# A change to a kernel

A Trainium2 kernel in raw Bass. Each change is traced through the code before it is run; then its result is given, and at the end why.

## The inputs

From the reference program:

~~~python
D_MODEL = 1024
BATCH = 1
SEQ = 256
DEPTH = 2
CHUNK = 64
Q_BLOCK = 128
N_A_LAYERS = DEPTH // 2
N_B_LAYERS = DEPTH - N_A_LAYERS
CONV_WIDTH = 31
D_FF = 4 * D_MODEL
N_HEADS = 8
QK_NOPE_DIM = 128
QK_ROPE_DIM = 64
QK_HEAD_DIM = QK_NOPE_DIM + QK_ROPE_DIM
V_HEAD_DIM = 128
Q_LORA_RANK = 384
KV_LORA_RANK = 256
ROPE_BASE = 10000.0
RMS_EPS = 1e-6
LN_EPS = 1e-5
HEAD_DIM = 64
ROPE_DIM = HEAD_DIM // 4
ROPE_THETA = 500000.0
N_FOX_HEADS = 8
N_DSA_HEADS = 8
N_MOBA_HEADS = D_MODEL // HEAD_DIM
DSA_KV_RANK = 128
DSA_NOPE_DIM = HEAD_DIM - ROPE_DIM
DSA_V_DIM = HEAD_DIM
N_IDX_HEADS = 4
IDX_DIM = 64
DSA_TOPK_MAX = 256
MOBA_BLOCK = 256
MOBA_TOPB_MAX = 3
D_FF_2 = 2816
CONV_WIDTH_2 = 3
MOBA_Q_CHUNK = 16
EPS = 1e-6
N_EVEN = (DEPTH + 1) // 2
N_ODD = DEPTH // 2
FOX_WIDTH = N_FOX_HEADS * HEAD_DIM
DSA_WIDTH = N_DSA_HEADS * HEAD_DIM
EVEN_IN_DIM = sum(EVEN_SIZES)
ODD_IN_DIM = 3 * N_MOBA_HEADS * HEAD_DIM
_drawn_inputs = setup_inputs
def setup_inputs(seed=0):
    out = dict(first_inputs(seed))
    for name, value in second_inputs(seed + 1).items():
        if name != "x":
            out[name + "_2"] = value
    return out
def setup_inputs(seed=0):
    import zlib
    import numpy as np
    out = dict(_drawn_inputs(seed))
    spreads = {}
    factors = {'conv_b_pw1': 2.865,
     'conv_ln_b': 2.749,
     'mla_q_norm_g': 3.315,
     'attn_norm_2': 8.0,
     'ffn_norm_2': 8.0,
     'final_norm_2': 2.91,
     'b_fox_f_2': 5.232,
     'g_ckv_2': 8.0,
     'w_uk_2': 2.951,
     'conv_b_2': 8.0}
    for name, (base, spread) in spreads.items():
        noise = np.random.default_rng([zlib.crc32(name.encode()), seed]).standard_normal(out[name].shape)
        drawn = base * np.exp(spread * noise) if base else spread * noise
        out[name] = __import__('jax').numpy.asarray(drawn.astype(out[name].dtype))
    for name, factor in factors.items():
        out[name] = (out[name] * factor).astype(out[name].dtype)
    return out
~~~

## The kernel

This version passes the check below. Parts that the changes do not touch are left out, as marked.

~~~python
from contextlib import ExitStack
import numpy as np
import concourse.bass as bass
from concourse import mybir
P = 128
D = 1024
T = 256
DC = D // P
TT = T // P
D_FF = 4096
FC = D_FF // P
D_FF2 = 2816
# ... lines 13 to 21 left out
NOPE, ROPE = 128, 64
Q_RANK, KV_RANK = 384, 256
MOBA_HEADS = 16
HD = 64
ROPE2 = 16
IDX_HEADS = 4
TOPK = T // 4
CHUNK = 64
UNIT = 4096
HALF = UNIT // 2
SW = 256.0
SX = 4.0
SF = 1.0
INV = 1.0 / (SW * SX)
INVF = 1.0 / (SW * SF)
RMS_EPS = 1e-6
# ... lines 38 to 49 left out
STREAM = [("pw1", 4), ("pw2", 2), ("ff1_0", 8), ("ff2_0", 8), ("kv", 1), ("dq", 1), ("ukv", 1), ("uq", 2),
          ("wo", 2), ("ff1_1", 8), ("ff2_1", 8), ("even", 6), ("oute", 2), ("up_0", 11), ("down_0", 8),
          ("odd", 6), ("outo", 2), ("up_1", 11), ("down_1", 8)]
FIRST = {}
UNITS = 0
for _name, _n in STREAM:
# ... lines 56 to 62 stand in the diff
WHOLE, DOWN = (0, HALF), (0, DOWN_HALF)
def span_of(g):
    for layer in range(2):
        first = 2 * FIRST[f"down_{layer}"]
        if first <= g < first + 2 * dict(STREAM)[f"down_{layer}"]:
            return DOWN_HALF * (g % 2), DOWN_HALF
    return HALF * (g % 2), USED.get(g, HALF)
# ... lines 70 to 73 left out
FOX_PAIRS = HEADS // 2
QUARTER = HALF // 4
SPREAD = (1, 2 * FIRST["uq"] + 5, 2)
def spread(step, last):
# ... lines 78 to 85 stand in the diff
           ("final", DC), ("g_ckv", 1), ("taps2_0", TAPS2 * GC), ("taps2_1", TAPS2 * GC), ("b_cv_0", GC),
           ("b_cv_1", GC), ("b_fox", HEADS), ("w_uk2", 4 * P), ("w_uv2", HEADS * HD)]
VCOL = {}
VCOLS = 0
for _name, _n in VECTORS:
    VCOL[_name] = VCOLS
    VCOLS += _n
CONSTANTS = [("ident", P), ("ones", P), ("shares", P), ("rms_eps", 1), ("input_eps", 1), ("ln_eps", 1), ("mla_mask", SPAN),
             ("causal", SPAN), ("swap", P), ("swap2", P), ("cos", T), ("sin", T), ("upto", TT * T), ("pick", FOX_PAIRS), ("freq2", 1), ("sign2", 1)]
CCOL = {}
CCOLS = 0
for _name, _n in CONSTANTS:
    CCOL[_name] = CCOLS
    CCOLS += _n
NORMS = [("mix_pre_0", DC), ("mix_post_0", DC), ("ffn_pre_0", DC), ("ffn_post_0", DC), ("mix_pre_1", DC),
         ("kv_norm", KV_RANK // P), ("q_norm", Q_RANK // P), ("mix_post_1", DC), ("ffn_pre_1", DC),
         ("ffn_post_1", DC), ("attn_0", DC), ("g_ckv", 1), ("ffn2_0", DC), ("attn_1", DC), ("ffn2_1", DC),
         ("final", DC)]
NORM_AT = {}
NORM_CHUNKS = dict(NORMS)
for _i, (_name, _n) in enumerate(NORMS):
    NORM_AT[_name] = _i
def _starts(names):
    at, found = 0, {}
    for name in names:
# ... lines 111 to 116 stand in the diff
POSTS = ("mix_post_0", "ffn_post_0", "mix_post_1", "ffn_post_1")
SCALE_AT = _starts(["kv_norm", "q_norm", "g_ckv"])
SQUARE_AT = _starts(["mix_pre_0", "ffn_pre_0", "mix_pre_1", "kv_norm", "q_norm", "ffn_pre_1", "attn_0", "g_ckv", "ffn2_0",
                     "attn_1", "ffn2_1"])
BY_TOKEN = (*POSTS, "final")
ADDED_AT = {_name: (DC - 1) * _i for _i, _name in enumerate(BY_TOKEN)}
# ... lines 123 to 125 left out
SPLIT_AT = _starts(["mix_pre_0", "layer_norm", "ffn_pre_0", "mix_pre_1", "kv_norm", "q_norm", "ffn_pre_1", "attn_0",
                    "ffn2_0", "attn_1", "ffn2_1"])
def constants():
    c = np.zeros((P, CCOLS), np.float32)
    def put(name, value):
        value = np.asarray(value, np.float32)
        c[:value.shape[0], CCOL[name]:CCOL[name] + value.shape[1]] = value
# ... lines 133 to 143 left out
    swap = np.zeros((P, P))
# ... lines 145 to 168 left out
def conformer_mla_fox_dsa_moba_kernel(nc, w_stream, vec_dram, band_dram, const_dram, x_dram, pos_dram, out_dram):
    with ExitStack() as ctx:
        def sb(name, shape, dt=F32):
            return ctx.enter_context(nc.sbuf_tensor(name, shape, dt))
        def sem(name):
            return ctx.enter_context(nc.semaphore(name))
        staged = sb("staged", [P, 2, UNIT])
        w_hi = sb("w_hi", [P, 2, UNIT], F16)
        w_lo = sb("w_lo", [P, 2, UNIT], F16)
        vec = sb("vec", [P, VCOLS])
# ... lines 179 to 181 left out
        sq = sb("sq", [P, DC, T])
        xn = sb("xn", [P, DC, T])
        x_hi = sb("x_hi", [P, DC, T], F16)
        x_lo = sb("x_lo", [P, DC, T], F16)
        f_hi = sb("f_hi", [P, FC, T], F16)
        f_lo = sb("f_lo", [P, FC, T], F16)
        qT = sb("qT", [P, 12, T])
        kT = sb("kT", [P, 9, T])
        val = f_lo[:, FC // 2:, :].rearrange("p c t -> p (c t)").bitcast(F32).rearrange("p (t d) -> p t d", t=TT)
        stat = sb("stat", [P, 5, T])
        tmp = sb("tmp", [P, 4, T])
# ... lines 193 to 210 left out
        LATE_SCALE = stat[:, 2, :]
# ... lines 212 to 224 left out
        ps = ctx.enter_context(nc.psum_tensor("ps", [P, 8, 512], F32))
        STAT = ps[:, 7, 0:T]
        TOKEN_SUMS = ps[:, 6:8, 0]
        TOKEN_SCALE = ps[:, 5, 0:T]
        def v(name, i=0, n=1):
            return vec[:, VCOL[name] + i:VCOL[name] + i + n]
        def k(name, n=None):
            n = n or dict(CONSTANTS)[name]
            return cst[:, CCOL[name]:CCOL[name] + n]
# ... lines 234 to 236 left out
        landed = [[sem(f"landed_{i}_{e}") for e in range(2)] for i in range(2)]
        hi_split = sem("hi_split")
        lo_split = sem("lo_split")
        squared = sem("squared")
# ... lines 241 to 260 left out
        summed = sem("summed")
        inverted = sem("inverted")
        rooted = sem("rooted")
        scaled = sem("scaled")
        gains_scaled = sem("gains_scaled")
# ... lines 266 to 269 left out
        x_hi_ready = sem("x_hi_ready")
        x_lo_ready = sem("x_lo_ready")
# ... lines 272 to 275 left out
        product = {n: sem(f"{n}_product") for n, _ in STREAM}
        drained = {n: sem(f"{n}_drained") for n, _ in STREAM if n not in h_ready}
# ... lines 278 to 318 left out
        dots_relu = sem("dots_relu")
        dots_added = sem("dots_added")
        A = {s: sem(f"heads_{s}") for s in ("scores", "peak", "exp", "inv", "norm", "turn", "probsT", "out", "o_hi", "o_lo")}
        BEFORE = {"mla": (0, 0, 0), "even": (HEADS, HEADS, DC), "moba": (HEADS + DC, HEADS + 2 * DC, 2 * DC)}
# ... lines 323 to 330 stand in the diff
                    (qT[:, 8 + hd // 2, P * t:P * t + P], rope_keys[:, hd % 2, 0:n])]
        def mla_out(hd):
            return ps[:, (7, 3)[hd % 2], 0:T]
        MLA_SCALE = float(NOPE + ROPE) ** -0.5
        MLA_STEPS = HEADS + OUT_LAG + 1
        def pair_tile(p):
            return qT[:, 2 * p:2 * p + 2, :] if p < 6 else kT[:, 2 * (p - 6):2 * (p - 6) + 2, :]
# ... lines 338 to 355 left out
            return n if n < 3 else (n - 3) % 2
        ROPES = [(kT, 8), (qT, 8), (qT, 9), (qT, 10), (qT, 11)]
        ROPE_AT = {"mla": 0, "even": 5, "odd": 11}
# ... lines 359 to 364 stand in the diff
        block = ctx.enter_context(nc.Block())
        @block.sync
        def _(sp):
            for e in range(2):
                half = slice(DC // 2 * e, DC // 2 * e + DC // 2)
                sp.dma_start(h[:, half, :], x_dram[:, half, :]).then_inc((x_loaded, x_loaded_2)[e], 16)
                if not e:
                    small = VCOL["w_uk2"]
                    sp.dma_start(vec[:, 0:small], vec_dram[:, 0:small]).then_inc(gains_loaded, 16)
            for e in range(2):
                output = slice(D * e, D * e + D)
                sp.dma_start(staged[:, 0, output], w_stream[0, :, output]).then_inc((landed_early, landed[0][0])[e], 16)
            early = CCOL["mla_mask"]
            sp.dma_start(cst[:, 0:early], const_dram[:, 0:early]).then_inc(loaded, 16)
            sp.dma_start(staged[:, 0, HALF:], w_stream[0, :, HALF:]).then_inc(landed[0][1], 16)
            def load(u, s, e):
                at = slice(HALF * e, HALF * e + HALF)
                sp.dma_start(staged[:, s:s + 1, at], w_stream[bass.ds(u, 1), :, at].rearrange("u p n -> p u n")).then_inc(
# ... lines 383 to 413 left out
            def stream(first, end, columns):
                def unit(i, u, whole=False):
                    for e in range(2):
                        if not whole:
                            sp.wait_ge(lo_split, i * 4 + (2 * u - 3 + e))
                        elif e == 0:
                            sp.wait_ge(lo_split, 2 * u - 2)
                        at = slice(columns // 2 * e, columns // 2 * e + columns // 2)
                        sp.dma_start(staged[:, u % 2:u % 2 + 1, at],
                                     w_stream[bass.ds(i * 2 + u, 1), :, at].rearrange("u p n -> p u n")).then_inc(
                            landed[u % 2][e], 16)
# ... lines 425 to 445 left out
        def _(pe):
            def weights(s, o, n):
                return w_hi[:, s, o:o + n], w_lo[:, s, o:o + n]
            def features(out, s, o, kc, xh, xl, fresh=None):
                for c in range(kc):
                    if fresh:
                        fresh(c)
                    wh, wl = weights(s, o + P * c, P)
                    pe.matmul(out, wh, xh[:, c, :], start=(c == 0), stop=False)
                    pe.matmul(out, wh, xl[:, c, :], start=False, stop=False)
                    last = pe.matmul(out, wl, xh[:, c, :], start=False, stop=(c == kc - 1))
                return last
            def part(name, s, first, end, kc, xh, xl, c):
                for j in range(first, end):
                    out = ps[:, j, 0:T]
                    wh, wl = weights(s, (j * kc + c) * P, P)
# ... lines 462 to 466 left out
            def together(name, n, xh, xl, norm, squares=True):
                arrived(2 * FIRST[name] + (n - 1) // 2)
                for c in range(DC):
                    if squares and c:
                        add_square(norm, c - 1)
                    pe.wait_ge(x_hi_ready, SPLIT_AT[norm] + c + 1)
                    for j in range(n):
                        wh, wl = weights(FIRST[name] % 2, (j * DC + c) * P, P)
                        pe.matmul(ps[:, j, 0:T], wh, xh[:, c, :], start=(c == 0), stop=False)
                        pe.matmul(ps[:, j, 0:T], wl, xh[:, c, :], start=False, stop=False)
                    pe.wait_ge(x_lo_ready, SPLIT_AT[norm] + c + 1)
                    for j in range(n):
                        wh, wl = weights(FIRST[name] % 2, (j * DC + c) * P, P)
                        last = pe.matmul(ps[:, j, 0:T], wh, xl[:, c, :], start=False, stop=(c == DC - 1))
                        if c == DC - 1:
                            last.then_inc(product[name], 1)
            def rows(out, s, o, n, kc, xh, xl, t, fresh=None):
                for c in range(kc):
                    if fresh:
                        fresh(c)
                    wh, wl = weights(s, o + n * c, n)
# ... lines 488 to 492 left out
            def bank(name, n):
# ... lines 494 to 496 left out
            def arrived(g):
                pe.wait_ge(lo_split, g + 1)
# ... lines 499 to 536 left out
            def add_square(name, c):
                if c == 0:
                    pe.wait_ge(rooted, NORM_AT[name])
                pe.wait_ge(squared, SQUARE_AT[name] + c + 1)
                last = pe.matmul(STAT, k("ones"), sq[:, c, :], start=(c == 0), stop=(c == DC - 1))
                if c == DC - 1:
                    last.then_inc(summed, 1)
# ... lines 544 to 555 left out
            def columns(name):
                pe.wait_ge(inverted, NORM_AT[name] + 1)
                for t in range(TT):
                    last = pe.transpose(ps[:, 7, P * t:P * t + P], LATE_SCALE[:, P * t:P * t + P], k("ident"))
                last.then_inc(col_turned, 1)
            def linear(name, per_unit, xh, xl, fresh=None, done=0):
                u0 = FIRST[name]
                n = 0
                for u in range(u0, u0 + dict(STREAM)[name]):
                    for j in range(per_unit):
                        if n >= done:
                            if j in (0, (per_unit + 1) // 2) or n == done:
                                arrived(2 * u + (j >= (per_unit + 1) // 2))
                            features(ps[:, bank(name, n), 0:T], u % 2, j * DC * P, DC, xh, xl,
                                     fresh if n == 0 else None).then_inc(product[name], 1)
                        n += 1
            def swap(i):
                b, c = ROPES[i]
                if i >= 2:
                    pe.wait_ge(turned, i - 1)
                pe.matmul(ps[:, 4 + i % 2, 0:T], k("swap"), b[:, c, :], start=True, stop=True).then_inc(swapped, 1)
# ... lines 577 to 698 left out
            def second_gate(first, end):
                if first == 0:
                    pe.wait_ge(lo_split, 1)
                for c in range(first, end):
                    wh, wl = weights(u0 % 2, (DC + c) * P, P)
# ... lines 704 to 792 left out
            def mlp(layer):
                one, two = f"ff1_{layer}", f"ff2_{layer}"
                u0 = FIRST[one]
                def hidden_chunk(i, n):
                    s, j = n // 4, n % 4
                    if j % 2 == 0:
                        pe.wait_ge(lo_split, i * 4 + (2 * (u0 + s) + j // 2 + 1))
                    wait_from(pe, drained[one], i * 8 + (n + 1 - RING))
                    features(ps[:, n % RING, 0:T], (u0 + s) % 2, j * DC * P, DC, x_hi, x_lo).then_inc(product[one], 1)
# ... lines 802 to 809 left out
                pe.sem_inc(drained[two], 2)
                u0 = FIRST[two]
                with pe.Fori(0, dict(STREAM)[two] // 2) as i:
                    for s in range(2):
                        pe.wait_ge(lo_split, i * 4 + (2 * (u0 + s) + 2))
                        pe.wait_ge(drained[two], i * 2 + (s + 1))
                        features(ps[:, s, 0:T], (u0 + s) % 2, 0, FC, f_hi, f_lo,
                                 None if s else hidden(f_lo_ready[layer], FC)).then_inc(product[two], 1)
                sums(f"ffn_post_{layer}")
# ... lines 819 to 849 stand in the diff
                    b = bank("ukv", n)
                    for c in range(2):
                        o = HALF + D * c + 512 * half
                        wh, wl = weights(u % 2, o, 512)
                        xh, xl = (y[:, 8 + c, P * t:P * t + P] for y in (f_hi, f_lo))
                        pe.matmul(ps[:, b, :], xh, wh, start=(c == 0), stop=False)
                        pe.matmul(ps[:, b, :], xh, wl, start=False, stop=False)
                        last = pe.matmul(ps[:, b, :], xl, wh, start=False, stop=(c == 1))
                    last.then_inc(product["ukv"], 1)
                    n += 1
            u = FIRST["uq"]
            pe.wait_ge(x_lo_ready, SPLIT_AT["q_norm"] + Q_RANK // P)
            for j in range(12):
                if j in (0, 5, 10):
                    arrived(2 * u + (0, 1, 2)[(0, 5, 10).index(j)])
                if j < RING:
                    pe.wait_ge(drained["ukv"], 12 - RING + j + 1)
                b = bank("uq", j)
# ... lines 868 to 873 stand in the diff
                if j == 9:
                    pe.wait_ge(turned, 5)
                    pe.wait_ge(drained["uq"], 6)
                    attention(0, 2)
            attention(2, 3)
            pe.wait_ge(drained["uq"], 12)
            attention(3, behind="wo")
            linear("wo", 4, x_hi, x_lo, done=2)
# ... lines 882 to 888 left out
            def chunk(n, j, at, first=0, end=DC):
# ... lines 890 to 893 left out
                for c in range(first, end):
                    wh, wl = weights(u % 2, at + P * c, P)
# ... lines 896 to 900 left out
            def fox_values(t, first, end):
# ... lines 902 to 904 left out
                for c in range(first, end):
                    if c % (DC // 2) == 0:
                        arrived(2 * u + c // (DC // 2))
                    wh, wl = weights(u % 2, 512 * c, 512)
# ... lines 909 to 1035 left out
            def glu_mlp(layer):
                up, down = f"up_{layer}", f"down_{layer}"
                u0, units = FIRST[up], dict(STREAM)[up]
                def both_first():
                    arrived(2 * u0)
                    for c in range(DC):
                        pe.wait_ge(x_lo_ready, SPLIT_AT[f"ffn2_{layer}"] + c + 1)
                        for e in range(2):
                            wh, wl = weights(u0 % 2, (e * DC + c) * P, P)
# ... lines 1045 to 1051 left out
                def unit(i, s):
                    for j in range(2):
                        if isinstance(i, int) and i == s == j == 0:
                            both_first()
                            continue
                        pe.wait_ge(lo_split, i * 4 + (2 * (u0 + s) + j + 1))
                        n = 2 * s + j
                        sl = (u0 + s) % 2
                        wait_from(pe, drained[up], i * 4 + (n - 1))
                        features(ps[:, j, 0:T], sl, 2 * j * DC * P, DC, *g_in).then_inc(product[up], 1)
                        wait_from(pe, u_drained[layer], i * 4 + (n - 3))
                        features(ps[:, 2 + n, 0:T], sl, (2 * j + 1) * DC * P, DC, *g_in).then_inc(u_product[layer], 1)
# ... lines 1064 to 1089 left out
            def values(half, t, fresh=None):
                n, u = odd_values_at(half, t), u0 + ODD_VALUES[half]
                arrived(2 * u + 1)
                if n >= 3:
                    pe.wait_ge(drained["odd"], n - 1)
                rows(ps[:, odd_bank(n), :], u % 2, 0, 512, DC, x_hi, x_lo, t, fresh).then_inc(product["odd"], 1)
            def pair_product(p, which, first, end):
# ... lines 1097 to 1102 left out
                for c in range(first, end):
                    wh, wl = weights(u % 2, ((2 * (p % 2) + which) * DC + c) * P, P)
# ... lines 1105 to 1157 left out
            pe.wait_ge(rooted, NORM_AT["final"])
# ... lines 1159 to 1164 left out
            pe.wait_ge(last_squared, BY_TOKEN.index("final") + 1)
            for t in range(TT):
                last = pe.matmul(ps[:, 6 + t, 0:1], sq[:, DC - 1, P * t:P * t + P], k("ones", 1), start=False, stop=True)
            last.then_inc(summed, 1)
# ... lines 1169 to 1174 left out
        def _(act):
            def hi(g, s, at, n=HALF, o=None):
                o = HALF * (g % 2) if o is None else o
                act.wait_ge(landed[s][g % 2], at)
                act.activation(w_hi[:, s, o:o + n], staged[:, s, o:o + n], ACT.Copy, scale=SW).then_inc(hi_split, 1)
            def split(g):
# ... lines 1181 to 1186 stand in the diff
                ins = act.activation(w_hi[:, g // 2 % 2, o:o + QUARTER], staged[:, g // 2 % 2, o:o + QUARTER], ACT.Copy,
                                     scale=SW)
                if q == 3:
                    ins.then_inc(hi_split, 1)
            def squares(name, src, ready):
                for c in range(NORM_CHUNKS[name]):
                    ready(c)
                    act.activation(sq[:, c, :], src[:, c, :], ACT.Square).then_inc(squared, 1)
            def root(name):
                late = name in LATE
                act.wait_ge(summed, NORM_AT[name] + 1)
# ... lines 1198 to 1203 stand in the diff
                act.activation(by_token[:, 0:1], by_token[:, 11:12], ACT.Sqrt)
                act.wait_ge(ready, n)
                act.activation(sq[:, DC - 1, :], src, ACT.Square, bias=bias, scale=scale).then_inc(last_squared, 1)
            def begin(name, dst, ready, i, c, ahead=0, posted=None):
                if posted is None:
                    act.wait_ge(ready, i * 2 + (c + 1 + ahead))
                elif c:
                    act.wait_ge(ready, c)
# ... lines 1212 to 1222 stand in the diff
                act.activation(late_col[:], ps[:, 7, 0:T].rearrange("p (t q) -> p t q", t=TT)[:, :, 0], ACT.Copy).then_inc(
                    col_ready, 1)
            def his(name, dst):
                base = SCALE_AT[name]
                for c in range(NORM_CHUNKS[name]):
                    act.wait_ge(scaled, base + c + 1)
                    act.activation(dst[:, c, :], xn[:, c, :], ACT.Copy, scale=SX).then_inc(x_hi_ready, 1)
            def evac(name, n, dst, scale=INV, cols=T):
                act.wait_ge(product[name], n + 1)
                act.activation(dst, ps[:, n % RING, 0:cols], ACT.Copy, scale=scale).then_inc(drained[name], 1)
# ... lines 1233 to 1242 left out
            def joined(name, norm):
                def high(c):
                    act.wait_ge(h_ready[name], c + 1)
                    act.activation(g_in[0][:, c, :], h[:, c, :], ACT.Copy, scale=v(norm, c)).then_inc(x_hi_ready, 1)
# ... lines 1247 to 1331 left out
            def shift(j):
                for r in range(2):
# ... lines 1334 to 1336 left out
                    act.activation(shifted[:, j % 2, 0, 2 * r:2 * r + 2, :], ps[:, 4 + 2 * r:6 + 2 * r, 0:SHIFTED], ACT.Copy,
                                   scale=SX).then_inc(shift_hi, 1)
            def band(j):
                act.wait_ge(band_loaded[j % 4], 16 * (j // 4 + 1))
                n = TAP_SET * TAP_STEPS
                act.activation(banded[0][:, n * j:n * j + n, :].rearrange("p n b -> p (n b)"), staged_band(j), ACT.Copy,
                               scale=SW).then_inc(band_hi, 1)
# ... lines 1344 to 1383 left out
            def mlp(layer):
                one, two = f"ff1_{layer}", f"ff2_{layer}"
# ... lines 1386 to 1389 left out
                def hidden_chunk(i, n):
# ... lines 1391 to 1398 left out
                    act.activation(f_hi[:, bass.ds(i * 8 + n, 1), :], r, ACT.Square, scale=SF ** 0.5).then_inc(
# ... lines 1400 to 1405 left out
                if layer == 0:
                    act.wait_ge(tables, 1)
                    act.activation(tmp[:, 2, :], tmp[:, 0, :], ACT.Sin).then_inc(sines, 1)
                    act.activation(tmp[:, 3, :], tmp[:, 0, :], ACT.Sin, scale=0.5).then_inc(sines, 1)
                u0, units = FIRST[two], dict(STREAM)[two]
                def unit(i, s):
                    act.wait_ge(product[two], i * 2 + (s + 1))
                    for e in range(2):
                        g = 2 * (u0 + s) + e + 4
                        hi(g, g // 2 % 2, i * 16 + 16 * (g // 4 + 1))
# ... lines 1416 to 1422 stand in the diff
                u = FIRST[name] + dict(STREAM)[name] - 1
                act.wait_ge(product[name], dict(STREAM)[name])
# ... lines 1425 to 1452 stand in the diff
                if n == 2:
                    root("q_norm")
                if n == 5:
                    his("q_norm", f_hi[:, 10:13])
            split(2 * FIRST["dq"] + 5)
# ... lines 1458 to 1582 left out
            def glu_mlp(layer, last_stage):
# ... lines 1584 to 1588 left out
                u0, units = FIRST[up], dict(STREAM)[up]
# ... lines 1590 to 1619 left out
                def unit(i, s, splits=True, halves=DOWN):
                    act.wait_ge(product[down], i * 2 + (s + 1))
                    o, size = halves
                    for e in range(2 * splits):
                        g = 2 * (u0 + s) + e + 4
                        hi(g, g // 2 % 2, i * 16 + 16 * (g // 4 + 1), size, o + size * e)
                    if not last_stage:
                        begin("attn_1", x_hi, h_ready[down], i, s, 2)
# ... lines 1628 to 1641 left out
            def values(half, t):
                odd_evict(odd_values_at(half, t), val[:, t, 512 * half:512 * half + 512], late_col[:, t:t + 1], 512)
# ... lines 1644 to 1790 left out
        def _(dve):
            steps = [0]
            def step(ins):
                steps[0] += 1
                ins.then_inc(dve_step, 1)
                return steps[0]
            def chain(ins):
                dve.wait_ge(dve_step, step(ins))
            def lo(s, e, at, n=HALF, o=None):
                o = HALF * e if o is None else o
                dve.wait_ge(hi_split, at)
                dve.scalar_tensor_tensor(w_lo[:, s, o:o + n], staged[:, s, o:o + n], SW, w_hi[:, s, o:o + n],
                                         ALU.mult, ALU.subtract).then_inc(lo_split, 1)
            def split(g):
# ... lines 1805 to 1834 stand in the diff
            def post(name, norm, dst):
                dve.wait_ge(scale_rows, BY_TOKEN.index(name) + 1)
                for c in range(DC + 2):
                    if c < DC:
                        dve.scalar_tensor_tensor(m[:, c, :], m[:, c, :], v(name, c), TOKEN_SCALE, ALU.mult,
                                                 ALU.mult).then_inc(m_scaled, 1)
                    if c == 0:
                        dve.wait_ge(m_scaled, DC * POSTS.index(name) + 1)
                        dve.tensor_tensor(h[:, 0, :], h[:, 0, :], m[:, 0, :], ALU.add).then_inc(h_first, 1)
                    if c >= 2:
                        low(norm, c - 2, dst)
            def evac(name, n, dst, scale=INV):
                dve.wait_ge(product[name], n + 1)
                dve.tensor_scalar(dst, ps[:, n % RING, 0:T], scale, None, ALU.mult).then_inc(drained[name], 1)
            def add_square(src, c, at, loop=None):
                i, per = loop or (0, 0)
                dve.tensor_tensor(sq[:, c:c + 1, :], src, src, ALU.mult).then_inc(m_squared, 1)
                dve.wait_ge(m_squared, i * per + (at + 1))
                if at:
                    dve.wait_ge(m_added, i * per + at)
                dve.tensor_tensor(stat[:, 3:4, :], stat[:, 3:4, :], sq[:, c:c + 1, :], ALU.add).then_inc(m_added, 1)
# ... lines 1856 to 1872 left out
            def joined_into_h(name, norm, banks):
                def add(n):
# ... lines 1875 to 1916 left out
            def quarter(g, q):
# ... lines 1918 to 1920 left out
                ins = dve.scalar_tensor_tensor(w_lo[at], staged[at], SW, w_hi[at], ALU.mult, ALU.subtract)
# ... lines 1922 to 1974 left out
            def angles():
# ... lines 1976 to 1979 left out
                whole = 1.5 * 2.0 ** 23
# ... lines 1981 to 1988 left out
                dve.tensor_scalar(tmp[:, 0, :], sq[:, 1, :], 3.1415925, -3.1415925, ALU.min, ALU.max).then_inc(tables, 1)
# ... lines 1990 to 2004 left out
            at = slice(VCOL[SCALED_GAINS[0]], VCOL[SCALED_GAINS[-1]] + DC)
            dve.tensor_scalar(vec[:, at], vec[:, at], SX, None, ALU.mult).then_inc(gains_scaled, 1)
            dve.wait_ge(gains_scaled, 1)
            for c in range(DC):
                low("mix_pre_0", c, (x_hi, x_lo))
            for q in range(2):
                o = D * q
                dve.wait_ge((early_hi, hi_split)[q], 1)
# ... lines 2013 to 2018 stand in the diff
            def shift(j):
                for r in range(2):
                    dve.wait_ge(shift_hi, 2 * j + r + 1)
                    dve.scalar_tensor_tensor(shifted[:, j % 2, 1, 2 * r:2 * r + 2, :], ps[:, 4 + 2 * r:6 + 2 * r, 0:SHIFTED], SX,
                                             shifted[:, j % 2, 0, 2 * r:2 * r + 2, :], ALU.mult, ALU.subtract).then_inc(
                        shift_lo, 1)
            for j in range(DC):
                gate, value = m[:, 2 * (j % 2), :], m[:, 2 * (j % 2) + 1, :]
                dve.wait_ge(product["pw1"], 2 * j + 1)
                dve.tensor_tensor(gate, ps[:, 2 * j % 3, 0:T], LATE_SCALE, ALU.mult).then_inc(drained["pw1"], 1)
# ... lines 2029 to 2033 left out
                dve.tensor_tensor(value, ps[:, (2 * j + 1) % 3, 0:T], LATE_SCALE, ALU.mult).then_inc(drained["pw1"], 1)
# ... lines 2035 to 2080 left out
            def mlp(layer):
                one, two = f"ff1_{layer}", f"ff2_{layer}"
# ... lines 2083 to 2086 left out
                def hidden_low(i, n):
# ... lines 2088 to 2090 left out
                    dve.scalar_tensor_tensor(f_lo[:, at, :], f, SF, f_hi[:, at, :], ALU.mult, ALU.subtract).then_inc(
# ... lines 2092 to 2104 left out
                with dve.Fori(1, dict(STREAM)[one] // 2) as i:
                    for n in range(8):
                        hidden_chunk(i, n)
                hidden_low(0, FC - 1)
                split(2 * FIRST[two] + 3)
                if layer == 0:
# ... lines 2111 to 2123 stand in the diff
                        g = 2 * (u0 + s) + e + 4
                        lo(g // 2 % 2, e, i * 4 + (g + 1))
                last = dict(STREAM)[two] // 2 - 1
# ... lines 2127 to 2158 stand in the diff
                split(2 * FIRST["ukv"] + 4 + e)
            for i in range(1, 5):
                rope(i)
            u0 = FIRST["uq"]
# ... lines 2163 to 2170 left out
            dve.wait_ge(inverted, NORM_AT["attn_0"] + 1)
# ... lines 2172 to 2291 left out
            def glu_mlp(layer):
# ... lines 2293 to 2336 left out
                u0, units = FIRST[down], dict(STREAM)[down]
                if layer:
                    chain(dve.memset(stat[:, 3, :], 0.0))
                def unit(i, s, splits=True, halves=DOWN):
# ... lines 2341 to 2356 left out
                        dve.scalar_tensor_tensor(x_lo[:, at, :], hc, vec[:, bass.ds(i * 2 + (VCOL["attn_1"] + s), 1)],
                                                 x_hi[:, at, :], ALU.mult, ALU.subtract).then_inc(x_lo_ready, 1)
# ... lines 2359 to 2414 left out
def columns(w):
    r, n = w.shape
    return list(np.ascontiguousarray(w.reshape(r // P, P, n // P, P).transpose(2, 1, 0, 3)).reshape(n // P, P, r))
def whole(w):
    r, n = w.shape
    return np.ascontiguousarray(w.reshape(r // P, P, n).transpose(1, 0, 2)).reshape(P, r // P * n)
def stream_of(a):
    out = np.zeros((UNITS, P, UNIT), np.float32)
    def put(name, unit, at, blocks):
        for b in blocks:
            out[FIRST[name] + unit, :, at:at + b.shape[1]] = b
            at += b.shape[1]
    def fill(name, chunks, per_unit, first=0):
        for u in range(0, len(chunks), per_unit):
            put(name, first + u // per_unit, 0, chunks[u:u + per_unit])
    def woven(w):
        c = columns(w)
        n = len(c) // 2
        return c[:n], c[n:]
    first, gate = woven(a["conv_w_pw1"][0])
    fill("pw1", [x for g, y in zip(gate, first) for x in (g, y)], 4)
    fill("pw2", columns(a["conv_w_pw2"][0]), 4)
    for layer in range(2):
# ... lines 2438 to 2445 stand in the diff
    uq = columns(np.concatenate([uq[:, :, NOPE:].reshape(Q_RANK, -1), uq[:, :, :NOPE].reshape(Q_RANK, -1)], axis=1))
    put("uq", 0, 0, uq[0:5])
    put("uq", 0, HALF, uq[5:10])
    put("uq", 1, 0, uq[10:12])
    fill("wo", columns(a["mla_w_o"][0]), 4)
# ... lines 2451 to 2454 left out
    dq, ckv, dkr, iq, ik, iw = np.split(w, np.cumsum([wide, P, ROPE2, IDX_HEADS * HD, HD]), axis=1)
# ... lines 2456 to 2465 left out
    for layer in range(2):
# ... lines 2467 to 2488 left out
    def put(name, value):
        x = np.asarray(value, np.float32).reshape(-1, P).T
        out[:, VCOL[name]:VCOL[name] + x.shape[1]] = x
    for layer in range(2):
# ... lines 2493 to 2527 left out
~~~

## The check

Each version is built for the chip and then run in the instruction-level simulator with its race detector on. The run must end, and the outputs must be finite and agree with the reference within bounds. A version can fail by a data race, a semaphore race, a deadlock, NaN or inf, wrong values, a read of memory that it has not written, or a refusal by the build. The simulator fills memory that was never written with NaN and refuses most reads of bytes that still belong to an earlier tile. The race detector takes semaphore waits and drains, with what follows from them, as order. Queue order serves between TensorE's matmuls and transposes, except in the row-tile case below; on another engine it does not order a compute instruction's write after an earlier compute instruction's read, whatever the distance. It also counts as data races, when nothing orders them, two engines on one PSUM bank and 32-partition quadrant, reads included; two matmuls from different row tiles of one tiling mode into one bank and quadrant; and two Pool instructions in which different Q7 cores both read or both write the same 16 partitions, the cores being counted from each operand's start partition. A wait on an engine's compute instruction covers its earlier compute instructions. Most reads of SBUF or PSUM bytes last written under another tensor's name are refused, padding included.

## Change 1, to the kernel above

~~~diff
--- before.py
+++ after.py
@@ -56,7 +56,7 @@
     FIRST[_name] = UNITS
     UNITS += _n
 HALVES = 2 * UNITS
-USED = {2 * FIRST["kv"] + 1: 3 * D - HALF, 2 * FIRST["dq"] + 1: 3 * D - HALF, 2 * FIRST["uq"]: 5 * Q_RANK,
+USED = {2 * FIRST["uq"]: 5 * Q_RANK,
         2 * FIRST["uq"] + 1: 5 * Q_RANK, 2 * FIRST["uq"] + 2: 2 * Q_RANK, 2 * FIRST["uq"] + 3: 1,
         2 * FIRST["even"] + 2: D, 2 * FIRST["even"] + 3: 1}
 DOWN_HALF = D_FF2 // 2
@@ -78,8 +78,10 @@
     first, g, halves = SPREAD
     n = step - first
     return [(g + q // 4, q % 4) for q in range(max(n, 0), 4 * halves if last else min(n + 1, 4 * halves))]
-SCALED_GAINS = ("mix_pre_0", "ffn_pre_0", "mix_pre_1", "kv_in", "ffn_pre_1", "attn_0", "ffn2_0", "attn_1", "ffn2_1")
-VECTORS = [*((_name, DC) for _name in SCALED_GAINS), ("mix_post_0", DC),
+SCALED_GAINS = ("mix_pre_0", "ffn_pre_0", "ffn_pre_1", "attn_0", "ffn2_0", "attn_1", "ffn2_1")
+WEIGHT_GAINS = {"kv": "kv_in", "dq": "mix_pre_1"}
+GAINED = 3 * P
+VECTORS = [*((_name, DC) for _name in SCALED_GAINS), *((_name, DC) for _name in WEIGHT_GAINS.values()), ("mix_post_0", DC),
            ("mix_post_1", DC),
            ("ffn_post_0", DC), ("ffn_post_1", DC), ("b_pw1", 2 * DC),
            ("b_dw", DC), ("ln_g", DC), ("ln_b", DC), ("b_pw2", DC), ("q_norm", Q_RANK // P), ("kv_norm", KV_RANK // P),
@@ -111,6 +113,8 @@
         found[name] = at
         at += NORM_CHUNKS.get(name, DC)
     return found
+LATENT = ("kv_norm", "q_norm")
+INVERTED = {**NORM_AT, "kv_norm": NORM_AT["mix_pre_1"], "q_norm": NORM_AT["kv_norm"], "mix_pre_1": NORM_AT["q_norm"]}
 LATE = ("mix_pre_0", "ffn_pre_0", "mix_pre_1", "ffn_pre_1", "attn_0", "ffn2_0", "attn_1", "ffn2_1")
 LATE_ADDED = ("ffn2_0", "attn_1", "ffn2_1")
 ADDED_CHUNKS = {"ffn2_0": DC // 2, "attn_1": DC, "ffn2_1": DC // 2}
@@ -323,8 +327,8 @@
         def before(kind):
             groups, heads, chunks = BEFORE[kind]
             return {s: chunks if s in ("o_hi", "o_lo") else heads if s == "peak" else groups for s in A}
-        q_in_hi = sem("q_in_hi")
-        q_in_lo = sem("q_in_lo")
+        eps_terms = sem("eps_terms")
+        key_scaled = sem("key_scaled")
         def mla_terms(hd, t):
             n = P * (t + 1)
             return [(qT[:, hd, P * t:P * t + P], kT[:, hd, 0:n]),
@@ -359,6 +363,9 @@
         ODD_ROWS = 15
         def added_before(name):
             return sum(ADDED_CHUNKS[n] - 1 for n in LATE_ADDED[:LATE_ADDED.index(name)])
+        def gained_columns(c):
+            o = HALF * (c // (DC // 2)) + GAINED * (c % (DC // 2))
+            return slice(o, o + GAINED)
         def wait_from(engine, semaphore, value):
             if not isinstance(value, int) or value > 0:
                 engine.wait_ge(semaphore, value)
@@ -819,31 +826,51 @@
                 keep_warm(4)
             mlp(0)
             pe.wait_ge(late_loaded, 48)
-            together("kv", 2, f_hi, f_lo, "mix_pre_1")
+            def with_gain(name, first, c):
+                u = FIRST[name]
+                if c % (DC // 2) == 0:
+                    arrived(2 * u + c // (DC // 2))
+                o = gained_columns(c).start
+                for j in range(3):
+                    wh, wl = weights(u % 2, o + P * j, P)
+                    pe.matmul(ps[:, first + j, 0:T], wh, f_hi[:, c, :], start=(c == 0), stop=False)
+                    pe.matmul(ps[:, first + j, 0:T], wl, f_hi[:, c, :], start=False, stop=False)
+                if name == "kv":
+                    pe.wait_ge(x_lo_ready, SPLIT_AT["mix_pre_1"] + c + 1)
+                for j in range(3):
+                    wh, wl = weights(u % 2, o + P * j, P)
+                    last = pe.matmul(ps[:, first + j, 0:T], wh, f_lo[:, c, :], start=False, stop=(c == DC - 1))
+                    if c == DC - 1:
+                        last.then_inc(product[name], 1)
+            def latent_sums(name):
+                pe.wait_ge(rooted, NORM_AT[name])
+                pe.wait_ge(eps_terms, len(LATENT))
+                pe.matmul(STAT, k("ones"), tmp[:, LATENT.index(name), :], start=True, stop=False)
+                for c in range(NORM_CHUNKS[name]):
+                    pe.wait_ge(squared, SQUARE_AT[name] + c + 1)
+                    last = pe.matmul(STAT, k("ones"), sq[:, c, :], start=False, stop=(c == NORM_CHUNKS[name] - 1))
+                last.then_inc(summed, 1)
+            for c in range(DC):
+                if c:
+                    add_square("mix_pre_1", c - 1)
+                pe.wait_ge(x_hi_ready, SPLIT_AT["mix_pre_1"] + c + 1)
+                with_gain("kv", 0, c)
             add_square("mix_pre_1", DC - 1)
-            linear("kv", 3, f_hi, f_lo, done=2)
-            u = FIRST["dq"]
-            for j in range(3):
-                if j != 1:
-                    arrived(2 * u + j // 2)
-                features(ps[:, 4 + j, 0:T], u % 2, j * D, DC, x_hi, x_lo,
-                         None if j else lambda c: pe.wait_ge(q_in_lo, c + 1)).then_inc(product["dq"], 1)
-                if j == 0:
-                    sums("kv_norm")
+            for c in range(DC):
+                with_gain("dq", 4, c)
+                if c == 2:
+                    latent_sums("kv_norm")
             u = FIRST["ukv"]
             arrived(2 * u)
             pe.wait_ge(x_lo_ready, SPLIT_AT["kv_norm"] + KV_RANK // P)
-            pe.wait_ge(drained["kv"], 3)
+            pe.wait_ge(drained["kv"], 1)
             n = 0
             for j in range(HEADS):
                 b = bank("ukv", n)
                 features(ps[:, b, 0:T], u % 2, 2 * P * j, 2, f_hi[:, 8:10], f_lo[:, 8:10]).then_inc(product["ukv"], 1)
                 n += 1
                 if j == 2:
-                    sums("q_norm")
-                if j == 3:
-                    pe.wait_ge(drained["dq"], 3)
-                    swap(0)
+                    latent_sums("q_norm")
             arrived(2 * u + 1)
             for half in range(2):
                 for t in range(TT):
@@ -868,6 +895,9 @@
                 s, o = ((u % 2, 384 * j) if j < 5 else (u % 2, HALF + 384 * (j - 5)) if j < 10 else
                         ((u + 1) % 2, 384 * (j - 10)))
                 features(ps[:, b, 0:T], s, o, 3, f_hi[:, 10:13], f_lo[:, 10:13]).then_inc(product["uq"], 1)
+                if j == 1:
+                    pe.wait_ge(key_scaled, 1)
+                    swap(0)
                 if 2 <= j < 6:
                     pe.wait_ge(drained["uq"], j - 1)
                     swap(j - 1)
@@ -1181,6 +1211,15 @@
                 if g < HALVES:
                     o, n = span_of(g)
                     hi(g, g // 2 % 2, 16 * (g // 4 + 1), n, o)
+            def with_gain(name, chunks):
+                s = FIRST[name] % 2
+                for c in chunks:
+                    g = 2 * FIRST[name] + c // (DC // 2)
+                    at = gained_columns(c)
+                    act.wait_ge(landed[s][g % 2], 16 * (g // 4 + 1))
+                    ins = act.activation(w_hi[:, s, at], staged[:, s, at], ACT.Copy, scale=v(WEIGHT_GAINS[name], c))
+                    if c % (DC // 2) == DC // 2 - 1:
+                        ins.then_inc(hi_split, 1)
             def quarter(g, q):
                 o = HALF * (g % 2) + QUARTER * q
                 act.wait_ge(landed[g // 2 % 2][g % 2], 16 * (g // 4 + 1))
@@ -1198,6 +1237,9 @@
                 if name in BY_TOKEN:
                     act.activation(by_token[:, 0:2], TOKEN_SUMS, ACT.Sqrt, bias=k("rms_eps"), scale=1.0 / D).then_inc(rooted, 1)
                     return
+                if name in LATENT:
+                    act.activation(stat[:, 3, :], STAT, ACT.Sqrt, scale=INV ** -2 / (P * NORM_CHUNKS[name])).then_inc(rooted, 1)
+                    return
                 act.activation(stat[:, 0, :], STAT, ACT.Sqrt, bias=k("input_eps" if late else "rms_eps"),
                                scale=(INV ** -2 if late else 1.0) / (P * NORM_CHUNKS[name])).then_inc(rooted, 1)
             def last_square(ready, n, src, scale=1.0, bias=0.0):
@@ -1212,11 +1254,8 @@
                 else:
                     act.wait_ge(h_first, POSTS.index(posted) + 1)
                 at = bass.ds(i * 2 + c, 1)
-                act.activation(dst[:, at, :], h[:, at, :], ACT.Copy,
-                               scale=vec[:, bass.ds(i * 2 + (VCOL["kv_in" if name == "mix_pre_1" else name] + c), 1)]
-                               ).then_inc(x_hi_ready, 1)
-                if name == "mix_pre_1":
-                    act.activation(x_hi[:, at, :], h[:, at, :], ACT.Copy, scale=v(name, c)).then_inc(q_in_hi, 1)
+                gain = SX if name == "mix_pre_1" else vec[:, bass.ds(i * 2 + (VCOL[name] + c), 1)]
+                act.activation(dst[:, at, :], h[:, at, :], ACT.Copy, scale=gain).then_inc(x_hi_ready, 1)
                 act.activation(sq[:, at, :], h[:, at, :], ACT.Square).then_inc(squared, 1)
             def columns(n):
                 act.wait_ge(col_turned, n)
@@ -1416,7 +1455,12 @@
                 with act.Fori(0, units // 2 - 1) as i:
                     unit(i, 0)
                     unit(i, 1)
-                unit(units // 2 - 1, 0)
+                if layer == 0:
+                    act.wait_ge(gains_scaled, 2)
+                    act.wait_ge(product[two], units - 1)
+                    with_gain("kv", range(DC))
+                else:
+                    unit(units // 2 - 1, 0)
                 last_square(product[two], DC, ps[:, 1, 0:T], INVF)
                 root(f"ffn_post_{layer}")
             def last_halves(name, e):
@@ -1425,28 +1469,25 @@
                 split(2 * u + e + 4)
             act.wait_ge(gains_scaled, 1)
             mlp(0)
-            last_halves("ff2_0", 0)
+            act.wait_ge(product["ff2_0"], dict(STREAM)["ff2_0"])
+            with_gain("dq", range(3))
             for c in range(DC):
                 begin("mix_pre_1", f_hi, h_ready["ffn_0"], 0, c, posted="ffn_post_0")
-            last_halves("ff2_0", 1)
+            with_gain("dq", range(3, DC))
             root("mix_pre_1")
-            u0 = FIRST["kv"]
-            act.wait_ge(product["kv"], 2)
-            split(2 * u0 + 4)
-            squares("kv_norm", kT, lambda c: act.wait_ge(drained["kv"], c + 1))
+            def latent_squares(name, banks, made):
+                for c in range(NORM_CHUNKS[name]):
+                    act.wait_ge(product[made], c + 1)
+                    act.activation(sq[:, c, :], ps[:, banks[c], 0:T], ACT.Square, scale=INV).then_inc(squared, 1)
+            latent_squares("kv_norm", (0, 1), "kv")
             act.wait_ge(product["kv"], 3)
-            split(2 * u0 + 5)
-            u0 = FIRST["dq"]
-            def square_latent(n):
-                act.wait_ge(drained["dq"], n + 1)
-                act.activation(sq[:, n, :], qT[:, n, :], ACT.Square).then_inc(squared, 1)
+            act.activation(kT[:, 8, :], ps[:, 2, 0:T], ACT.Copy).then_inc(drained["kv"], 1)
             root("kv_norm")
-            square_latent(0)
-            square_latent(1)
+            split(2 * FIRST["kv"] + 4)
             his("kv_norm", f_hi[:, 8:10])
-            square_latent(2)
-            act.wait_ge(product["dq"], 3)
-            split(2 * u0 + 4)
+            split(2 * FIRST["kv"] + 5)
+            latent_squares("q_norm", (4, 5, 6), "dq")
+            split(2 * FIRST["dq"] + 4)
             u0 = FIRST["ukv"]
             for n in range(8):
                 evac("ukv", n, kT[:, n, :])
@@ -1805,30 +1846,39 @@
                 if g < HALVES:
                     o, n = span_of(g)
                     lo(g // 2 % 2, g % 2, g + 1, n, o)
+            def with_gain(name, chunks):
+                s = FIRST[name] % 2
+                for c in chunks:
+                    g = 2 * FIRST[name] + c // (DC // 2)
+                    at = gained_columns(c)
+                    dve.wait_ge(hi_split, g + 1)
+                    ins = dve.scalar_tensor_tensor(w_lo[:, s, at], staged[:, s, at], v(WEIGHT_GAINS[name], c), w_hi[:, s, at],
+                                                   ALU.mult, ALU.subtract)
+                    if c % (DC // 2) == DC // 2 - 1:
+                        ins.then_inc(lo_split, 1)
             def invert(name):
                 dve.wait_ge(rooted, NORM_AT[name] + 1)
+                if name in LATENT:
+                    dve.reciprocal(stat[:, 1, :], stat[:, 3, :]).then_inc(inverted, 1)
+                    return
                 if name in BY_TOKEN:
                     dve.reciprocal(by_token[:, 2:4], by_token[:, 0:2]).then_inc(inverted, 1)
                     return
                 dve.reciprocal(LATE_SCALE if name in LATE else stat[:, 1, :], stat[:, 0, :]).then_inc(inverted, 1)
             def low(name, c, dst):
                 dve.wait_ge(x_hi_ready, SPLIT_AT[name] + c + 1)
-                dve.scalar_tensor_tensor(dst[1][:, c, :], h[:, c, :], v("kv_in" if name == "mix_pre_1" else name, c),
+                dve.scalar_tensor_tensor(dst[1][:, c, :], h[:, c, :], SX if name == "mix_pre_1" else v(name, c),
                                          dst[0][:, c, :], ALU.mult, ALU.subtract).then_inc(x_lo_ready, 1)
-                if name == "mix_pre_1":
-                    dve.wait_ge(q_in_hi, c + 1)
-                    dve.scalar_tensor_tensor(x_lo[:, c, :], h[:, c, :], v(name, c), x_hi[:, c, :], ALU.mult,
-                                             ALU.subtract).then_inc(q_in_lo, 1)
             def x_lows(name, c, dst):
                 dve.wait_ge(x_hi_ready, SPLIT_AT[name] + c + 1)
                 dve.scalar_tensor_tensor(dst[1][:, c, :], xn[:, c, :], SX, dst[0][:, c, :], ALU.mult,
                                          ALU.subtract).then_inc(x_lo_ready, 1)
-            def scale(name, src, gain, dst):
+            def scale(name, first, dst):
                 n = NORM_CHUNKS[name]
-                dve.wait_ge(inverted, NORM_AT[name] + 1)
+                dve.wait_ge(inverted, INVERTED[name] + 1)
                 for c in range(n + 1):
                     if c < n:
-                        dve.scalar_tensor_tensor(xn[:, c, :], src[:, c, :], v(gain, c), stat[:, 1, :], ALU.mult,
+                        dve.scalar_tensor_tensor(xn[:, c, :], ps[:, first + c, 0:T], v(name, c), stat[:, 1, :], ALU.mult,
                                                  ALU.mult).then_inc(scaled, 1)
                     if c:
                         x_lows(name, c - 1, dst)
@@ -2013,6 +2063,9 @@
                 dve.scalar_tensor_tensor(w_lo[:, 0, o:o + D], staged[:, 0, o:o + D], SW, w_hi[:, 0, o:o + D],
                                          ALU.mult, ALU.subtract).then_inc((early_lo, lo_split)[q], 1)
             split(1)
+            at = slice(VCOL["kv_in"], VCOL["mix_pre_1"] + DC)
+            dve.tensor_scalar(vec[:, at], vec[:, at], SW, None, ALU.mult).then_inc(gains_scaled, 1)
+            dve.wait_ge(gains_scaled, 2)
             invert("mix_pre_0")
             dve.wait_ge(inverted, NORM_AT["mix_pre_0"] + 1)
             u0 = FIRST["pw1"]
@@ -2111,13 +2164,13 @@
                     angles()
                 u0 = FIRST[two]
                 chain(dve.memset(stat[:, 3, :], 0.0))
-                def unit(i, s, splits=True):
+                def unit(i, s, splits=True, squares=False):
                     dve.wait_ge(product[two], i * 2 + (s + 1))
-                    if not splits:
+                    if not splits and not squares:
                         dve.wait_ge(last_squared, BY_TOKEN.index(f"ffn_post_{layer}") + 1)
                     mc = m[:, bass.ds(i * 2 + s, 1), :]
                     dve.tensor_scalar(mc, ps[:, s:s + 1, 0:T], INVF, None, ALU.mult).then_inc(drained[two], 1)
-                    if splits:
+                    if splits or squares:
                         dve.wait_ge(drained[two], i * 2 + (s + 3))
                         add_square(mc, s, ADDED_AT[f"ffn_post_{layer}"] + s, (i, 2))
                     for e in range(2 * splits):
@@ -2127,32 +2180,31 @@
                 with dve.Fori(0, last) as i:
                     unit(i, 0)
                     unit(i, 1)
-                unit(last, 0)
+                unit(last, 0, layer == 1, True)
+                if layer == 0:
+                    with_gain("kv", range(DC))
                 unit(last, 1, False)
                 invert(f"ffn_post_{layer}")
                 post(f"ffn_post_{layer}", *(("mix_pre_1", (f_hi, f_lo)), ("attn_0", (x_hi, x_lo)))[layer])
-                split(2 * (u0 + 2 * last + 1) + 4)
+                if layer:
+                    split(2 * (u0 + 2 * last + 1) + 4)
             mlp(0)
+            with_gain("dq", range(DC))
+            dve.wait_ge(summed, NORM_AT["mix_pre_1"] + 1)
+            for e, name in enumerate(LATENT):
+                n = NORM_CHUNKS[name]
+                dve.tensor_scalar(tmp[:, e, :], STAT, n * RMS_EPS / D, n * RMS_EPS ** 2, ALU.mult, ALU.add).then_inc(eps_terms, 1)
+            invert("kv_norm")
+            scale("kv_norm", 0, (f_hi[:, 8:10], f_lo[:, 8:10]))
+            split(2 * FIRST["kv"] + 4)
+            split(2 * FIRST["kv"] + 5)
+            invert("q_norm")
+            scale("q_norm", 4, (f_hi[:, 10:13], f_lo[:, 10:13]))
+            split(2 * FIRST["dq"] + 4)
             invert("mix_pre_1")
-            dve.wait_ge(inverted, NORM_AT["mix_pre_1"] + 1)
-            u0 = FIRST["kv"]
-            def latent(name, n, dst, bank):
-                dve.wait_ge(product[name], n + 1)
-                dve.tensor_tensor(dst, ps[:, bank, 0:T], LATE_SCALE, ALU.mult).then_inc(drained[name], 1)
-            latent("kv", 0, kT[:, 0, :], 0)
-            split(2 * u0 + 3)
-            latent("kv", 1, kT[:, 1, :], 1)
-            split(2 * u0 + 4)
-            latent("kv", 2, kT[:, 8, :], 2)
-            latent("dq", 0, qT[:, 0, :], 4)
-            invert("kv_norm")
-            latent("dq", 1, qT[:, 1, :], 5)
-            scale("kv_norm", kT, "kv_norm", (f_hi[:, 8:10], f_lo[:, 8:10]))
-            latent("dq", 2, qT[:, 2, :], 6)
-            split(2 * u0 + 5)
-            split(2 * FIRST["dq"] + 4)
-            invert("q_norm")
-            scale("q_norm", qT, "q_norm", (f_hi[:, 10:13], f_lo[:, 10:13]))
+            dve.wait_ge(inverted, INVERTED["mix_pre_1"] + 1)
+            dve.wait_ge(drained["kv"], 1)
+            dve.tensor_tensor(kT[:, 8, :], kT[:, 8, :], LATE_SCALE, ALU.mult).then_inc(key_scaled, 1)
             rope(0)
             split(2 * FIRST["dq"] + 5)
             for e in range(2):
@@ -2438,8 +2490,10 @@
         fill(f"ff1_{layer}", columns(a["w_ff1"][layer]), 4)
         fill(f"ff2_{layer}", columns(a["w_ff2"][layer]), 1)
     kr = a["kv_w_kr"]
-    put("kv", 0, 0, columns(np.concatenate([a["kv_w_dkv"], kr, kr], axis=1)))
-    put("dq", 0, 0, columns(a["mla_w_dq"][0]))
+    for name, w in (("kv", np.concatenate([a["kv_w_dkv"], kr, kr], axis=1)), ("dq", a["mla_w_dq"][0])):
+        w = whole(w)
+        for e in range(2):
+            put(name, 0, HALF * e, [w[:, GAINED * DC // 2 * e:GAINED * DC // 2 * (e + 1)]])
     put("ukv", 0, 0, columns(a["kv_w_uk"]))
     put("ukv", 0, HALF, [whole(a["kv_w_uv"])])
     uq = a["mla_w_uq"][0].reshape(Q_RANK, HEADS, NOPE + ROPE)
~~~

### Trace

Step 1. The hunks, in order.
- USED loses the kv and dq second halves, so `span_of` gives HALF for them.
- SCALED_GAINS loses two names. WEIGHT_GAINS and GAINED=384 appear, and VECTORS is reordered.
- LATENT and INVERTED renumber the `inverted` waits.
- `q_in_hi` and `q_in_lo` go; `eps_terms` and `key_scaled` come. `gained_columns` indexes the weight layout.
- PE: `with_gain` for kv (banks 0-2) and dq (banks 4-6). `latent_sums` writes STAT (bank 7). PE's wait on `drained["kv"]` shrinks to 1, its wait on `drained["dq"]` goes, and `swap(0)` moves into the uq loop.
- ACT: `with_gain` on `w_hi`; a latent root into `stat[:, 3, :]`; `begin` uses SX; squares come straight from PSUM; the rope key is copied to `kT[:, 8, :]`.
- DVE: `with_gain` on `w_lo`; latent invert and `scale` from PSUM; weight gains times SW; eps terms from STAT into `tmp[:, 0:2, :]`; the late inverse comes last.
- Host: kv and dq are packed with `whole`, four 384-column chunks per half.

Step 2. Weight layout. `whole(w)` on [1024, 384] gives [128, 3072]. Each half gets 384*4 = 1536 columns. `gained_columns(5)` starts at 2048 + 384 = 2432, which is chunk 1 of half 1, hence chunk 5. PE reads 128 columns at o + 128j. The layout matches, and all 1536 columns are written by `with_gain` on both engines.

Step 3. Unit counts. pw1 0-3, pw2 4-5, ff1_0 6-13, ff2_0 14-21, so kv = 22 (slot 0) and dq = 23 (slot 1). kv halves are g = 44, 45 and dq halves are 46, 47. Does ACT overwrite slot 0 while unit 20 still reads it? `act.wait_ge(product[two], units - 1)` is 7, the product of unit 20. For dq, `product["ff2_0"]` at 8 covers unit 21. DVE waits `hi_split, g + 1` (45 to 48), raised by ACT after those waits, so `w_lo` is covered too. Each half raises each semaphore once, on its fourth chunk, and the counts 45 to 48 continue the old sequence.

Step 4. Gains. DVE scales `VCOL["kv_in"]` to `VCOL["mix_pre_1"] + DC`, 16 adjacent columns, and raises `gains_scaled` to 2. ACT waits for 2 before reading. DVE itself waits for 2. `gains_loaded` covers columns below `w_uk2`. These columns are outside the SCALED_GAINS range. Closed.

Step 5. Inverse counts. NORM_AT: mix_pre_1 4, kv_norm 5, q_norm 6. The DVE order is kv_norm, q_norm, mix_pre_1, raising `inverted` to 5, 6, 7. INVERTED + 1 gives 5, 6, 7. The `rooted` order stays mix_pre_1 = 5, kv_norm = 6, q_norm = 7, and `invert("mix_pre_1")` needs 5, long met. No cycle here.

Step 6. Arithmetic of the latent norm. With S the sum of h squares and r² = 1/(S/D + eps), the wanted factor is r/sqrt(mean(y²)r² + eps) = 1/sqrt(mean(y²) + eps(S/D + eps)). Each partition of tmp holds n*eps*S/D + n*eps². Summing 128 partitions with ones and dividing by P*n gives eps*S/D + eps². The factor INV**-2 makes the reciprocal carry INV, which multiplies the undescaled PSUM latent. Squares use `scale=INV`. The values agree.

Step 7. STAT, bank 7. PE ends `add_square("mix_pre_1", DC - 1)` and raises `summed` to 5. Who reads bank 7 after that? ACT in `root("mix_pre_1")`: `act.wait_ge(summed, NORM_AT[name] + 1)`, so 5, then `act.activation(stat[:, 0, :], STAT, ACT.Sqrt, ...).then_inc(rooted, 1)`. DVE: `dve.wait_ge(summed, NORM_AT["mix_pre_1"] + 1)`, also 5, then two `dve.tensor_scalar(tmp[:, e, :], STAT, ...)` raising `eps_terms`. Is one of the reads held for the other?

Step 8. Candidate orders from ACT's Sqrt to DVE. The Sqrt raises `rooted` to 5. DVE's first wait on that count or a higher one is `invert("kv_norm")`, for 6, after the two tensor_scalars. The `with_gain("dq", ...)` before them waits `hi_split` 47 and 48, raised by ACT before `root("mix_pre_1")`. Neither puts the Sqrt ahead of the DVE reads.

Step 9. Candidate orders from DVE to the Sqrt. `eps_terms` is awaited only by PE, in `latent_sums`: `pe.wait_ge(eps_terms, len(LATENT))`. ACT between `with_gain("dq", range(3, DC))` and the Sqrt waits only on `landed` and `summed`. Its earlier waits, those on `h_first` and `h_ready` among them, are met before the DVE eps terms. `summed` 5 is raised by PE before either reader. So the two engines read the same bank, all four quadrants, with nothing between them. The Trainium skill's PSUM page says a ScalarE read with a VectorE read in one bank and quadrant also raises the collision, and the check counts reads.

Step 10. Could timing keep them apart? DVE still has the dq low split, which follows the ACT high split and may delay it past the Sqrt. That is duration, not a semaphore order. The detector takes only waits and drains as order, so the finding stands.

Step 11. Remaining places. PE's rewrite of bank 7 waits `rooted` 5 and `eps_terms` 2, so it follows both readers. Banks 0 and 1: ACT squares, then DVE `scale` after `inverted` 5, which follows `rooted` 6; ordered. Bank 2: one ACT copy, then `drained["kv"]` 1 before ukv. Banks 4-6: ACT squares precede `rooted` 7, and DVE `scale` follows it. `stat[:, 3, :]` is rewritten by `root("q_norm")` after `his("kv_norm")` waited `scaled`, behind the first reciprocal. `swap(0)` waits `key_scaled`, raised after `drained["kv"]` and `inverted` 7.

Step 12. Forecast. The arithmetic, layout and counts hold, and no cycle of waits shows. The one fault found is the pair of bank 7 reads after `summed` 5: ACT's Sqrt of STAT and DVE's eps terms. It is unordered on every schedule and is met before the latent work. The expected result is a data race, in its PSUM bank form.

Verdict before the run: it fails with a data race (chance of passing: 6 in 100).

### Result

The version failed with a data race.

~~~text
PsumBankConflict: PSUM bank conflict (core 0): Activation READ(ps) and the earlier DVE READ(ps) both use PSUM bank 7, partitions 0-31, and nothing orders them: the earlier instruction is DVE instruction #318 and engine Activation is only synchronized with DVE instructions through #308.
Prior Instruction I-10590 : DVE TensorScalarPtr out=[dt.float32@tmp_set+256:[[1024, 128], [1, 256]]] in=[dt.float32@ps_set+3584:[[4096, 128], [1, 256]], 0.0000000029296875, 0.000000000003] op0=AluOpType.mult reverse0=False op1=AluOpType.add reverse1=False apply_transpose=False is_tensor_scalar_addr=False is_scalar_tensor_tensor=False is_tensor_tensor_scan=False negate_second_output=False  update:S[eps_terms]++1
Current Instruction I-8135 : ACT Activation wait:S[summed]>=5 out=[dt.float32@stat_set:[[1280, 128], [1, 256]]] in=[dt.float32@ps_set+3584:[[4096, 128], [1, 256]], dt.float32@cst_set+385:[[2441, 128], [1, 1]], 1024, 0] func=ActivationFunctionType.Sqrt  update:S[rooted]++1
~~~

## Trying a fix

Steps 7 to 9 found this pair. `summed` 5 releases both: I-8135 is ACT's Sqrt of STAT, raising `rooted`; I-10590 is the DVE eps term, instruction #318, while ACT is synchronized with DVE only through #308. DVE must wait for the Sqrt's own `rooted` count, 5, which already follows `summed` 5.

~~~diff
--- before.py
+++ after.py
@@ -2191,5 +2191,5 @@
             mlp(0)
             with_gain("dq", range(DC))
-            dve.wait_ge(summed, NORM_AT["mix_pre_1"] + 1)
+            dve.wait_ge(rooted, NORM_AT["mix_pre_1"] + 1)
             for e, name in enumerate(LATENT):
                 n = NORM_CHUNKS[name]
~~~

The Sqrt completes before either DVE read of bank 7, and PE's rewrite still waits for `eps_terms` 2. No cycle arises: the Sqrt needs `summed` 5, whose kv weights DVE split earlier, and the dq splits stand before it. `rooted` 6 follows `eps_terms`, hence this wait, so no semaphore race appears. No count or buffer changes. What remains is a later fault in the latent chain or left-out lines that the first one hid. Chance of passing: 86 in 100.

The patched version passed the check.

The pass confirms that the wait on `rooted` 5 orders the Sqrt before both DVE reads of bank 7, with no new deadlock; the patched version was not run on a chip. It cures the fault and gives up only an overlap of reads that was not allowed. "DVE must wait" says too much: ACT waiting for `eps_terms` 2 before the Sqrt would order the pair too.

## Why change 1 failed

The rule is in the check and the Trainium skill's PSUM page: two engines on one bank and 32-partition quadrant collide, reads included. The two constants in the message are 3e-6/1024 and 3e-12, so its DVE read is the q_norm term, with n = 3. The kv_norm term has the same gap.

Before the change no DVE instruction read STAT here: `invert("mix_pre_1")` read `stat[:, 0, :]` after `rooted`.

A chip would be harmed too if the reads overlap: the PSUM page reports error 1004 and mostly wrong data for colliding reads. Whether they would overlap is not shown, since DVE's dq low split stands before its reads and may delay them past the Sqrt.

The trace in hindsight. Steps 7 to 9 decided it, and they hold. Recounted: kv is unit 22 and dq 23, their halves take `hi_split` from 45 to 48, and `rooted` and `inverted` each run 5, 6, 7, in different orders of the norms. The message bears out step 10: possible delay through the dq split gave no order. What step 4 says `gains_loaded` covers is printed in the sync block; the wait for it ahead of the gain scaling is in left-out lines. The pass of the patched version agrees with steps 2 to 6 and 11 in the simulator, and no second fault showed.

To carry over. When a change lets a second engine read a PSUM bank and quadrant that another engine already reads after the same increment, look for a wait, direct or through a chain of waits, that puts one reader after the other's completion; a shared wait on the producer does not order the two reads.
